# A change to a kernel

A Trainium2 kernel in Tile for eight cores. Each change is traced through the code before it is run; then its result is given, and at the end why.

## The inputs

From the reference program:

~~~python
D_MODEL = 1024
BATCH = 1
SEQ = 256
DEPTH = 1
GDN_HEADS = 8
GDN_DK = 128
GDN_DV = 128
GDN_CONV = 4
GDN_CHUNK = 64
NSA_HEADS = 8
NSA_GROUPS = 2
NSA_DH = 128
CMP_BLOCK = 32
CMP_STRIDE = 16
CMP_HIDDEN = 256
SEL_BLOCK = 64
SEL_TOPN = 16
WINDOW = 512
NSA_Q_BLOCK = 32
FORCE_BONUS = 1000.0
REL_BUCKETS = 32
REL_MAX_DIST = 1024
FFN_HIDDEN = ((8 * D_MODEL + 3 * 256 - 1) // (3 * 256)) * 256
NORM_EPS = 1e-6
GDN_QK_W = GDN_HEADS * GDN_DK
GDN_V_W = GDN_HEADS * GDN_DV
NSA_W = NSA_HEADS * NSA_DH
NSA_KV_W = NSA_GROUPS * NSA_DH
IN_SPLITS = (GDN_QK_W, GDN_QK_W, GDN_V_W, GDN_V_W, GDN_HEADS, GDN_HEADS,
             NSA_W, 6 * NSA_KV_W, 3 * NSA_HEADS, 2 * D_MODEL)
IN_WIDTH = sum(IN_SPLITS)
kernel_name = "hybrid_gdn_nsa_gated_merge_swiglu"
_drawn_inputs = setup_float32
def setup_float32(seed: int = 0) -> dict:
    key = jax.random.key(0)
    ks = jax.random.split(key, 21)
    L = DEPTH
    f32 = jnp.float32
    def nrm(k, shape, scale):
        return jax.random.normal(k, shape, f32) * scale
    dt = jnp.exp(jax.random.uniform(ks[5], (L, GDN_HEADS), f32, math.log(1e-3), math.log(1e-1)))
    return {
        "x": nrm(ks[0], (BATCH, SEQ, D_MODEL), 1.0),
        "norm1_w": 1.0 + nrm(ks[1], (L, D_MODEL), 0.02),
        "w_in": nrm(ks[2], (L, D_MODEL, IN_WIDTH), D_MODEL ** -0.5),
        "conv_w": nrm(ks[3], (L, GDN_CONV, 2 * GDN_QK_W + GDN_V_W), GDN_CONV ** -0.5),
        "a_log": jnp.log(jax.random.uniform(ks[4], (L, GDN_HEADS), f32, 1.0, 16.0)),
        "dt_bias": dt + jnp.log(-jnp.expm1(-dt)),
        "gdn_norm_w": 1.0 + nrm(ks[6], (L, GDN_DV), 0.02),
        "cmp_pe": nrm(ks[7], (L, 2, CMP_BLOCK, NSA_DH), 0.02),
        "cmp_w1": nrm(ks[8], (L, 2, CMP_BLOCK * NSA_DH, CMP_HIDDEN), (CMP_BLOCK * NSA_DH) ** -0.5),
        "cmp_w2": nrm(ks[9], (L, 2, CMP_HIDDEN, NSA_DH), CMP_HIDDEN ** -0.5),
        "q_norm_w": 1.0 + nrm(ks[10], (L, NSA_DH), 0.02),
        "k_norm_w": 1.0 + nrm(ks[11], (L, 3, NSA_DH), 0.02),
        "rel_bias": nrm(ks[12], (REL_BUCKETS, NSA_HEADS), 0.5),
        "w_proj_a": nrm(ks[13], (L, GDN_V_W, D_MODEL), GDN_V_W ** -0.5),
        "w_proj_b": nrm(ks[14], (L, NSA_W, D_MODEL), NSA_W ** -0.5),
        "w_out": nrm(ks[15], (L, D_MODEL, D_MODEL), D_MODEL ** -0.5),
        "norm2_w": 1.0 + nrm(ks[16], (L, D_MODEL), 0.02),
        "w_gate": nrm(ks[17], (L, D_MODEL, FFN_HIDDEN), D_MODEL ** -0.5),
        "w_up": nrm(ks[18], (L, D_MODEL, FFN_HIDDEN), D_MODEL ** -0.5),
        "w_down": nrm(ks[19], (L, FFN_HIDDEN, D_MODEL), FFN_HIDDEN ** -0.5),
    }
def setup_float32(seed=0):
    import zlib
    import numpy as np
    out = dict(_drawn_inputs(seed))
    spreads = {}
    factors = {'norm1_w': 4.28,
     'gdn_norm_w': 8.0,
     'cmp_pe': 43.521,
     'q_norm_w': 8.0,
     'k_norm_w': 8.0,
     'norm2_w': 13.517,
     'rel_bias': 4.98}
    for name, (base, spread) in spreads.items():
        noise = np.random.default_rng([zlib.crc32(name.encode()), seed]).standard_normal(out[name].shape)
        drawn = base * np.exp(spread * noise) if base else spread * noise
        out[name] = jnp.asarray(drawn.astype(out[name].dtype))
    for name, factor in factors.items():
        out[name] = (out[name] * factor).astype(out[name].dtype)
    return out
def setup_inputs():
    return {k: jnp.asarray(v).astype(jnp.bfloat16) for k, v in setup_float32(0).items()}
~~~

## The kernel

This version passes the check below. Parts that the changes do not touch are left out, as marked.

~~~python
import numpy as np
import ml_dtypes
import concourse.bass as bass
import concourse.tile as tile
from concourse import mybir
AF = mybir.ActivationFunctionType
OP = mybir.AluOpType
AX = mybir.AxisListType
F32 = mybir.dt.float32
BF = mybir.dt.bfloat16
NEG = -1e30
EPS = 1e-6
GROUPS = [list(range(8))]
BUCKET_EDGES = [16, 21, 27, 35, 46, 59, 77, 99, 128, 166, 216]
def input_shard_spec():
# ... lines 16 to 24 left out
        "w_proj_b": (None, None, ax),
        "w_out": (None, None, ax),
        "w_gate": (None, None, ax),
        "w_up": (None, None, ax),
        "w_down": (None, ax, None),
# ... lines 30 to 36 stand in the diff
            return f
# ... lines 38 to 44 stand in the diff
    i = np.arange(128)
    ident = np.eye(128)
    anti = np.eye(128)[::-1]
    upper = (i[:, None] <= i[None]).astype(np.float64)
    mask_lo = np.where(i[:, None] > i[None], 0.0, NEG)
# ... lines 50 to 53 left out
    m32 = blk(32) & ~blk(8)
# ... lines 55 to 58 left out
    mlo8 = np.where(m8 & (i[:, None] > i[None]), 0.0, NEG)
    big = np.concatenate([anti, upper, mask_lo, mask_up, mlo8, m32, m128, valid], 1)
    dist = 255 - np.arange(512)
    d = np.maximum(dist, 0)
    buck = np.where(d < 16, d, 15 + sum((d >= e).astype(np.int64) for e in BUCKET_EDGES))
    oh = (np.arange(32)[:, None] == buck[None]) & (dist >= 0)[None]
    gm = np.where(dist >= 0, 0.0, NEG)[None]
    return [a.astype(np.float32).astype(ml_dtypes.bfloat16) for a in (ident, big, np.concatenate([oh, gm], 0))]
def kernel(tc, ins, outs):
    nc = tc.nc
    V, S, T, G, SY = (_InOrder(tc, e) for e in (nc.vector, nc.scalar, nc.tensor, nc.gpsimd, nc.sync))
# ... lines 70 to 73 left out
    with (
        tc.sbuf_pool(name="sb", bufs=1) as sb,
        tc.sbuf_pool(name="wk", bufs=2) as wk,
        tc.psum_pool(name="ps", bufs=1) as ps,
    ):
        def t_(shape, dt, name):
            return sb.tile(shape, dt, name=name)
        def pg(name, dt=F32, n=512):
# ... lines 82 to 97 stand in the diff
        ident = t_([128, 128], BF, "ident")
        x = [t_([128, 1024], BF, f"x{a}") for a in range(2)]
        va = t_([8, 128], BF, "va")
        ohs = t_([33, 512], BF, "ohs")
        relb = t_([33, 1], BF, "relb")
# ... lines 103 to 109 left out
        vb = t_([21, 128], BF, "vb")
        wkv = t_([128, 8, 2, 128], BF, "wkv")
        wcr = t_([128, 8, 128], BF, "wcr")
        cw2 = t_([128, 2, 2, 128], BF, "cw2")
        wnq = t_([128, 8, 128], BF, "wnq")
        cw1 = [t_([128, 8, 256], BF, f"cw1{h}") for h in range(2)]
        hk = t_([128, 384], BF, "hk")
        gdram = nc.dram_tensor("gdram", [1, 512], BF)
        grow = t_([1, 512], BF, "grow")
        c1src = ins["cmp_w1"][0, 0].rearrange("(r p) c -> p r c", p=128)
        def wload(tile_ap, off, n=128):
            SY.dma_start(out=tile_ap, in_=w_in[0, :, bass.ds(off, n)].rearrange("(k p) c -> p k c", p=128))
        SY.dma_start(out=ident[:], in_=id_d[:])
        S.dma_start(out=x[0][:], in_=ins["x"][0, 0:128, :])
        S.dma_start(out=x[1][:], in_=ins["x"][0, 128:256, :])
        SY.dma_start(out=va[:], in_=ins["norm1_w"][:, :].rearrange("o (k p) -> (o k) p", p=128))
        S.preload_act_table_set("natural_log_exp_and_others")
        spid = nc.sync.partition_id()
        G.dma_start(out=hp2[:, 0:1], in_=ins["a_log"][:, :].to_broadcast([128, 1]))
        G.dma_start(out=hp2[:, 1:2], in_=ins["dt_bias"][:, :].to_broadcast([128, 1]))
        wload(wk_[:], spid * 128 + 1024)
        SY.dma_start(
            out=vc_[:],
            in_=ins["conv_w"][0].rearrange("t (s c) -> t s c", s=3)[:, :, bass.ds(spid * 128, 128)],
# ... lines 134 to 137 left out
        SY.dma_start(out=relb[0:32, :], in_=ins["rel_bias"][:, :])
# ... lines 139 to 144 left out
        SY.dma_start(out=vb[5:21, :], in_=ins["cmp_pe"][0, 0])
        SY.dma_start(out=vb[0:1, :], in_=ins["gdn_norm_w"][:, :])
        SY.dma_start(out=vb[1:2, :], in_=ins["norm2_w"][:, :])
        SY.dma_start(out=vb[2:3, :], in_=ins["q_norm_w"][:, :])
        SY.dma_start(out=vb[3:4, :], in_=ins["k_norm_w"][0, 0:1, :])
        wload(wcr[:], (spid % 4) // 2 * 256 + (spid // 4) * 128 + 5136)
        SY.dma_start(out=cw1[0][:], in_=c1src[:, 0:8, :])
        SY.dma_start(out=cw1[1][:], in_=c1src[:, 8:16, :])
        def loads_b():
            SY.dma_start(out=gdram[:, :], in_=grow[:])
            wload(wnq[:], spid * 128 + 4112)
            SY.dma_start(out=cw2[:], in_=ins["cmp_w2"][0].rearrange("v (j p) d -> p v j d", p=128))
            SY.dma_start(out=hk[:], in_=bass.AP(gdram[:, :].tensor, 0, [[1, 128], [1, 384]]))
        wz = t_([128, 512], BF, "wz")
        V.memset(wz[:], 0.0)
        ones32 = t_([128, 128], F32, "ones32")
# ... lines 161 to 169 stand in the diff
        for nm_ in "kqv":
            pad = t_([128, 260], BF, "pad" + nm_)
            V.memset(pad[:, 0:3], 0.0)
            pads.append(pad)
        V.memset(relb[32:33, :], 1.0)
        id32 = t_([128, 128], F32, "id32")
        V.tensor_copy(id32[:], ident[:])
        anti = cb[:, 0:128]
        mlo = cb[:, 256:384]
        mup = cb[:, 384:512]
        mlo8 = cb[:, 512:640]
        m32 = cb[:, 640:768]
        m128 = cb[:, 768:896]
        valid = cb[:, 896:898]
        def rsqrt(out_ap, in_ap, n):
            G.tensor_tensor(out=out_ap, in0=in_ap, in1=mhalf[0:in_ap.shape[0], 0:n], op=OP.pow)
# ... lines 186 to 190 left out
        vat = pn("vat", BF, 1024)
        T.transpose(vat[:, 0:8], va[:], ident[0:8, 0:8])
# ... lines 193 to 197 left out
        S.activation(junk0[:], x[0][:], AF.Square, accum_out=ssx[:, 0:1])
        S.activation(junk1[:], x[1][:], AF.Square, accum_out=ssx[:, 1:2])
        hT = t_([128, 8, 256], BF, "hT")
        xps = [pn("xp", BF, 1024) for _ in range(3)]
# ... lines 202 to 212 left out
        rstd = t_([128, 2], F32, "rstd")
# ... lines 214 to 231 left out
        up32 = t_([128, 128], F32, "up32")
        G.tensor_copy(up32[:], cb[:, 128:256])
        hTh = t_([128, 8, 128], BF, "hTh")
        rstdh = t_([128, 1], F32, "rstdh")
# ... lines 236 to 240 left out
        def proj(w, part=None, pp=None):
            pp = pn("pp") if pp is None else pp
            ks = korder if part is None else korder[4 * part:4 * part + 4]
            for k in ks:
                T.matmul(pp[:, 0:256], lhsT=w[:, k, :], rhs=hT[:, k, :], start=(k == korder[0]), stop=(k == korder[-1]))
            return pp if part == 0 else pp[:, 0:256]
        warm(5)
        ppk = proj(wk_)
# ... lines 249 to 255 left out
        T.matmul(rbp[:, 0:256], lhsT=ones32[:], rhs=drs[:].rearrange("p a c -> p (a c)"), start=True, stop=True)
        abf = t_([128, 2, 48], F32, "abf")
        V.tensor_tensor(abf[:], abv, rstd[:].unsqueeze(2).to_broadcast([128, 2, 48]), OP.mult)
        za = t_([128, 2], F32, "za")
        V.tensor_scalar(za[:], abf[:, :, bass.ds(vpid, 1)].rearrange("p a o -> p (a o)"), hp2[:, 1:2], None, OP.add)
# ... lines 261 to 264 left out
        V.tensor_tensor(pads[0][:, 3:259], ppk, rbc[:], OP.mult)
        nega = t_([128, 1], F32, "nega")
        S.activation(nega[:], hp2[:, 0:1], AF.Exp)
        ez = t_([128, 2], F32, "ez")
        S.activation(ez[:], nab[:], AF.Exp)
        lz = t_([128, 2], F32, "lz")
        S.activation(lz[:], ez[:], AF.Ln, bias=1.0)
        S.preload_act_table_set("exp_and_others")
        kqT = t_([128, 2, 256], BF, "kqT")
        v2T = t_([128, 256], BF, "v2T")
        def conv(pad, tap0):
            cp = pg("cp")
            for i in range(4):
                T.matmul(cp[:, 0:256], lhsT=cdg[:, tap0 + i, :], rhs=pad[:, i:i + 256], start=(i == 0), stop=(i == 3))
            return cp[:, 0:256]
        def silu2(cp, out_ap, nm):
            th = wk.tile([128, 256], F32, name="th" + nm, tag="th", bufs=3)
            S.activation(th[:], cp, AF.Tanh, scale=0.5)
            V.scalar_tensor_tensor(out_ap, th[:], 1.0, cp, OP.add, OP.mult)
        cpk = conv(pads[0], 4)
# ... lines 285 to 299 stand in the diff
        V.tensor_copy(gsel[:, :, 1:4], abf[:, :, bass.ds(vpid * 3 + 24, 3)])
        silu2(cpk, kqT[:, 0, :], "k")
        cpq = conv(pads[1], 0)
        kkp = pn("kkp")
        kkv = kkp[:].rearrange("p (s c i) -> p c s i", c=2, s=2)
        for c in range(2):
            T.matmul(kkv[:, c, 0, :], lhsT=kqT[:, 0, c * 128:(c + 1) * 128], rhs=kqT[:, 0, c * 128:(c + 1) * 128], start=True, stop=True)
        sqkq = t_([128, 2, 256], BF, "sqkq")
        V.tensor_tensor(sqkq[:, 0, :], kqT[:, 0, :], kqT[:, 0, :], OP.mult)
        ssp = pn("ssp")
        for c in range(2):
            T.matmul(ssp[:, c:c + 1], lhsT=sqkq[:, 0, c * 128:(c + 1) * 128], rhs=ones1[:], start=True, stop=True)
# ... lines 312 to 321 stand in the diff
        sg = t_([128, 2, 4], F32, "sg")
        ssk = t_([128, 2], F32, "ssk")
        rks = t_([128, 2], F32, "rks")
# ... lines 325 to 335 stand in the diff
        V.tensor_tensor(arow[:], sg[:, :, 0], rks[:], OP.mult)
        rsqrt(rk[:], ssk[:], 2)
        Am = t_([128, 2, 128], BF, "Am")
        A8 = t_([128, 2, 128], BF, "A8")
        A32 = t_([128, 2, 128], BF, "A32")
# ... lines 341 to 343 left out
        gp = pn("gp")
        T.matmul(gp[0:1, :], lhsT=relb[:], rhs=ohs[:], start=True, stop=True)
        ppv = proj(wv_, 0)
        thq = wk.tile([128, 256], F32, name="thq", tag="th", bufs=3)
        S.activation(thq[:], cpq, AF.Tanh, scale=0.5)
        S.copy(grow[:], gp[0:1, :])
        loads_b()
        for c in range(2):
            V.scalar_tensor_tensor(A8[:, c, :], kkv[:, c, 0, :], arow[:, c:c + 1], dlo8[:, c, :], OP.mult, OP.mult)
            T.transpose(ntps[c][:, 0:128], A8[:, c, :], ident[:])
            if c == 0:
                ppv = proj(wv_, 1, ppv)
# ... lines 356 to 361 stand in the diff
        nsc1 = t_([128, 1], F32, "nsc1")
        Pm = t_([128, 2, 128], BF, "Pm")
        kdec = t_([128, 128], BF, "kdec")
        rv = t_([128, 2, 128], BF, "rv")
        eq = t_([128, 2], F32, "eq")
        vec = t_([128, 21], F32, "vec")
        gw2 = t_([128, 1], F32, "gw2")
        zs = t_([128, 2, 128], F32, "zs")
        wgz = t_([128, 8, 128], BF, "wgz")
# ... lines 371 to 377 left out
        def gate(ap):
            G.memset(ap, 0.0)
        def loads_kv():
            gate(wgz[0:1, 0, 0:1])
            wload(wgz[:], spid * 128 + 3072)
            wload(wmg[:, :, 0, :], spid * 128 + 6696)
        def loads_cmp():
            gate(wmg[0:1, 0, 1, 0:1])
            wload(wmg[:, :, 1, :], spid * 128 + 7720)
            SY.dma_start(out=wpb[:], in_=ins["w_proj_b"][0].rearrange("(p k) c -> p k c", k=8))
            SY.dma_start(out=wpa[:], in_=ins["w_proj_a"][0].rearrange("(p k) c -> p k c", k=8))
            SY.dma_start(out=wot[:], in_=ins["w_out"][0].rearrange("(p k) c -> p k c", k=8))
            SY.dma_start(out=wfg[:], in_=ins["w_gate"][0].rearrange("(k p) c -> p k c", p=128))
        def loads_ffn2():
            gate(wfu[0:1, 0, 0:1])
            SY.dma_start(out=wfu[:], in_=ins["w_up"][0].rearrange("(k p) c -> p k c", p=128))
            SY.dma_start(out=wfd[:, 0:2, :], in_=ins["w_down"][0, 0:256, :].rearrange("(k p) c -> p k c", p=128))
            SY.dma_start(out=wfd[0:96, 2, :], in_=ins["w_down"][0, 256:352, :])
        ya = [t_([128, 128], BF, f"ya{c}") for c in range(2)]
        eva = [t_([128, 8, 128], BF, f"eva{c}") for c in range(2)]
        yb = [t_([128, 128], BF, f"yb{c}") for c in range(2)]
        evb = [t_([128, 8, 128], BF, f"evb{c}") for c in range(2)]
        ft = [0]
        def ftile(n=128):
            ft[0] += 1
            return wk.tile([128, n], BF, name=f"f{ft[0]}", tag=f"f{n}", bufs=14)
        def cp_(c, out_ap, in_ap, scale=None):
            if c == 0:
                if scale is None:
                    V.tensor_copy(out_ap, in_ap)
                else:
                    V.tensor_scalar(out_ap, in_ap, scale, None, OP.mult)
            elif scale is None:
                S.copy(out_ap, in_ap)
            else:
                S.activation(out_ap, in_ap, AF.Copy, scale=scale)
        def gdn():
            N = [A8[:, c, :] for c in range(2)]
# ... lines 416 to 428 stand in the diff
                Y.append(y)
                yield
            for c in range(2):
                p = pg("r2")
                n2t, n2 = n2s[c][:, 0:128], n2s[c][:, 128:256]
                y1 = Y[c][:, 0:128]
                T.matmul(p[:, 256:384], lhsT=n2, rhs=n2t, start=True, stop=True)
                T.matmul(p[:, 0:256], lhsT=ident[:], rhs=Y[c][:], start=True, stop=False)
                T.matmul(p[:, 0:128], lhsT=n2t, rhs=y1, start=False, stop=False)
                T.matmul(p[:, 128:256], lhsT=y1, rhs=n2t, start=False, stop=True)
# ... lines 439 to 445 stand in the diff
                y2 = Y2[c]
                T.matmul(p[:, 0:256], lhsT=ident[:], rhs=y2[:, 0:256], start=True, stop=False)
                T.matmul(p[:, 0:128], lhsT=y2[:, 256:384], rhs=y2[:, 0:128], start=False, stop=False)
                T.matmul(p[:, 128:256], lhsT=y2[:, 0:128], rhs=y2[:, 256:384], start=False, stop=True)
                xx = ftile(256)
                cp_(c, xx[:], p[:, 0:256])
                X.append(xx)
                yield
            ns, Y3, X2 = [], [], []
            for c in range(2):
                p = pg("r4")
                xt = X[c][:, 128:256]
                T.matmul(p[:, 0:128], lhsT=xt, rhs=A32[:, c, :], start=True, stop=True)
                T.matmul(p[:, 128:256], lhsT=A32[:, c, :], rhs=xt, start=True, stop=True)
# ... lines 460 to 462 left out
                if c == 0:
                    G.tensor_tensor(brk[:], sg[:, :, 0], rk[:], OP.mult)
                    G.tensor_scalar(hbrk[:], brk[:], 0.5, None, OP.mult)
                    for cc_ in range(2):
                        G.tensor_tensor(A128[:, cc_, :], Am[:, cc_, :], m128, OP.mult)
                yield
            for c in range(2):
# ... lines 470 to 472 left out
                T.matmul(p[:, 0:256], lhsT=ident[:], rhs=X[c][:], start=True, stop=False)
                T.matmul(p[:, 0:128], lhsT=nt, rhs=X[c][:, 0:128], start=False, stop=False)
                T.matmul(p[:, 128:256], lhsT=X[c][:, 0:128], rhs=nt, start=False, stop=True)
# ... lines 476 to 480 left out
            T.transpose(tkp[:, 0:128], kqT[:, 0, 0:128], ident[:])
            for c in range(2):
                T.transpose(tkp[:, (1 + c) * 128:(2 + c) * 128], v2T[:, c * 128:(c + 1) * 128], ident[:])
# ... lines 484 to 557 left out
                j2 = wk.tile([128, 128], BF, name="junko", tag="junko")
# ... lines 559 to 570 left out
            V.scalar_tensor_tensor(w1[:], ksp[:, 0:128], nsc1[:, 0:1], rv[:, 1, :], OP.mult, OP.add)
            qsp = pg("qsp")
            T.matmul(qsp[:, 0:128], lhsT=kqT[:, 1, 128:256], rhs=st[:], start=True, stop=True)
            norm_out(0, o0[:])
            S.activation(qse[:], qsp[:, 0:128], AF.Copy, scale=egc[:, 1:2])
# ... lines 576 to 581 left out
            T.matmul(o1p[:, 0:128], lhsT=Pm[:, 1, :], rhs=vn[:, 1, :], start=True, stop=True)
            o1 = t_([128, 128], F32, "o1")
            V.tensor_tensor(o1[:], o1p[:, 0:128], qse[:], OP.add)
# ... lines 585 to 588 left out
        pT = t_([128, 8, 128], BF, "pT")
        mgp = []
        sgm = t_([128, 2, 256], F32, "sgm")
        def mgates(b_):
            mp = pg("mp")
            for k in range(8):
                T.matmul(mp[:, 0:256], lhsT=wmg[:, k, b_, :], rhs=hT[:, k, :], start=(k == 0), stop=(k == 7))
            mgp.append(mp)
        def mgates2(b_):
            mr = wk.tile([128, 256], F32, name="mr", tag="mr")
            V.tensor_tensor(mr[:], mgp[b_][:, 0:256], rbc[:], OP.mult)
            mt = wk.tile([128, 256], F32, name="mt", tag="mt")
            S.activation(mt[:], mr[:], AF.Tanh, scale=0.5)
            G.tensor_scalar(sgm[:, b_, :], mt[:], 0.5, 0.5, OP.mult, OP.add)
        def nsa():
            kvp = pn("kvp")
            def kvmm(ks):
                for k in ks:
# ... lines 607 to 760 stand in the diff
                for j in range(2):
                    T.matmul(kcp[0:15, v_ * 128:(v_ + 1) * 128], lhsT=hs[:, v_, j, :], rhs=cw2[:, v_, j, :], start=(j == 0), stop=(j == 1))
# ... lines 763 to 852 stand in the diff
        for a in range(2):
            G.tensor_copy(xs[:, a, :], x[a][:, bass.ds(gpid * 128, 128)])
        S.preload_act_table_set("silu_and_others")
        mx = [t_([128, 128], BF, f"mx{c}") for c in range(2)]
# ... lines 857 to 869 left out
        def mstage(t):
            mp = pn("mstage")
            for b_, (wt, ev) in enumerate(((wpb, evb), (wpa, eva))):
                for k in range(8):
                    T.matmul(mp[:, (1 - b_) * 128:(2 - b_) * 128], lhsT=wt[:, k, :], rhs=ev[t][:, k, :], start=(k == 0), stop=(k == 7))
            tm = wk.tile([128, 2, 128], F32, name="tm", tag="tm")
            V.tensor_tensor(tm[:], mp[:, 0:256].rearrange("p (b c) -> p b c", b=2), sgm[:, :, t * 128:(t + 1) * 128], OP.mult)
            V.tensor_tensor(mx[t][:], tm[:, 0, :], tm[:, 1, :], OP.add)
            exchange(f"mx{t}", evm[t][:], mx[t][:], *AGP)
        def xstage(t):
            xp_ = pg("x2p")
            T.matmul(xp_[:, 0:128], lhsT=xs[:, t, :], rhs=ident[:], start=True, stop=False)
            for k in range(8):
                T.matmul(xp_[:, 0:128], lhsT=wot[:, k, :], rhs=evm[t][:, k, :], start=False, stop=(k == 7))
            V.tensor_scalar(h2[t][:], xp_[:, 0:128], vec[:, 1:2], None, OP.mult)
            exchange(f"h2{t}", evh[t][:], h2[t][:])
            sq2 = wk.tile([128, 128], BF, name="sq2", tag="sq2")
            S.activation(sq2[:], xp_[:, 0:128], AF.Square)
            V.tensor_copy(x2b[t][:], xp_[:, 0:128])
            T.matmul(xp_[:, 128:129], lhsT=sq2[:], rhs=ones1[:], start=True, stop=True)
# ... lines 890 to 955 left out
~~~

## The check

Each version is built for the chip and then run in the instruction-level simulator with its race detector on. The run must end, and the outputs must be finite and agree with the reference within bounds. A version can fail by a data race, a semaphore race, a deadlock, NaN or inf, wrong values, a read of memory that it has not written, or a refusal by the build. The simulator fills memory that was never written with NaN and refuses most reads of bytes that still belong to an earlier tile. Tile gives a tile its slot at its first write; tiles of one tag take their slots in the order in which the code first writes them, while other ready work may be reordered; a deadlock over slots is found when the kernel is built.

## Change 1, to the kernel above

~~~diff
--- before.py
+++ after.py
@@ -30,7 +30,16 @@
     }
 class _InOrder:
     def __init__(self, tc, eng):
-        self._tc, self._eng = tc, eng
+        self._tc, self._eng, self._last = tc, eng, None
+    def pin(self, ins):
+        if self._last is not None:
+            self._tc.add_manual_dep(
+                ins,
+                self._last.name,
+                mybir.DependencyInfo(mybir.DependencyClass.NoSync, mybir.DependencyReason.DATA),
+                reason="program order",
+            )
+        self._last = ins
     def __getattr__(self, name):
         f = getattr(self._eng, name)
         if name == "partition_id":
@@ -38,7 +47,7 @@
         def call(*a, **k):
             r = f(*a, **k)
             if r is not None and hasattr(r, "ins"):
-                self._tc.keep_in_program_order(r)
+                self.pin(r.ins)
             return r
         return call
 def _consts():
@@ -82,16 +91,21 @@
             return ps.tile([128, n], dt, name=name, tag="g", bufs=4)
         def pn(name, dt=F32, n=512):
             return ps.tile([128, n], dt, name=name, tag="n", bufs=4)
+        def send(cc, dst, src, recv, mode, pattern, sizes):
+            inc = cc.remote_dma_broadcast_einops(dst, src, remote_sem=recv, sizes=sizes, **{mode: pattern})
+            trig = next(i for i in reversed(nc.cur_bb.bb.instructions) if "RemoteDMABroadcast" in type(i).__name__ or "Broadcast" in type(i).__name__)
+            G.pin(trig)
+            return inc
         def exchange(name, dst, src, mode="repeat", pattern="R p f -> S p R f", sizes=None):
             with tc.collective(replica_groups=GROUPS, shared_outs=[dst], sems=1, stream=name) as cc:
                 (recv,) = cc.sems
-                inc = cc.remote_dma_broadcast_einops(dst, src, remote_sem=recv, sizes=sizes, **{mode: pattern})
+                inc = send(cc, dst, src, recv, mode, pattern, sizes)
                 cc.wait_inc(recv, inc, acquire=[dst])
         def exchange2(name, pairs, pattern, sizes):
             dsts = [d for d, _ in pairs]
             with tc.collective(replica_groups=GROUPS, shared_outs=dsts, sems=1, stream=name) as cc:
                 (recv,) = cc.sems
-                inc = sum(cc.remote_dma_broadcast_einops(d, p, remote_sem=recv, sizes=sizes, repeat=pattern) for d, p in pairs)
+                inc = sum(send(cc, d, p, recv, "repeat", pattern, sizes) for d, p in pairs)
                 cc.wait_inc(recv, inc, acquire=dsts)
         AGP = ("repeat", "R (q k) f -> S (R q) k f", {"k": 8})
         w_in = ins["w_in"]
@@ -161,9 +175,12 @@
         V.memset(ones32[:], 1.0)
         ones1 = t_([128, 1], BF, "ones1")
         V.memset(ones1[:], 1.0)
+        nones32 = t_([128, 128], F32, "nones32")
+        V.memset(nones32[:], -1.0)
         mhalf = t_([128, 8], F32, "mhalf")
         V.memset(mhalf[:], -0.5)
         vpid = nc.vector.partition_id()
+        tpid = nc.tensor.partition_id()
         gpid = nc.gpsimd.partition_id()
         G.dma_start(out=vb[4:5, :], in_=ins["k_norm_w"][0, bass.ds((gpid % 4) // 2 + 1, 1), :])
         pads = []
@@ -285,15 +302,20 @@
         sp = t_([128, 2], F32, "sp")
         V.scalar_tensor_tensor(sp[:], za[:], 0.0, lz[:], OP.max, OP.add)
         gd = t_([128, 2], F32, "gd")
-        V.tensor_scalar(gd[:], sp[:], nega[:, 0:1], -1.0, OP.mult, OP.mult)
+        V.tensor_scalar(gd[:], sp[:], nega[:, 0:1], None, OP.mult)
         gu = t_([128, 2, 128], F32, "gu")
         for c in range(2):
             V.tensor_scalar(gu[:, c, :], cb[:, 128:256], gd[:, c:c + 1], None, OP.mult)
         ppq = proj(wq_)
-        rowp = pn("rowp")
-        T.matmul(rowp[:, 0:256], lhsT=ones32[:], rhs=gu[:].rearrange("p a c -> p (a c)"), start=True, stop=True)
-        T.matmul(rowp[:, 256:258], lhsT=up32[:], rhs=gd[:], start=True, stop=True)
-        T.matmul(rowp[:, 258:260], lhsT=ones32[:], rhs=gd[:], start=True, stop=True)
+        def rows(ones, mask, nm):
+            p = pn(nm)
+            T.matmul(p[:, 0:256], lhsT=ones[:], rhs=gu[:].rearrange("p a c -> p (a c)"), start=True, stop=False)
+            for c in range(2):
+                T.matmul(p[:, c * 128:(c + 1) * 128], lhsT=ident[:], rhs=mask, start=False, stop=(c == 1))
+            return p
+        rw8 = rows(ones32, mlo8, "rw8")
+        T.matmul(rw8[:, 256:258], lhsT=up32[:], rhs=gd[:], start=True, stop=True)
+        T.matmul(rw8[:, 258:260], lhsT=ones32[:], rhs=gd[:], start=True, stop=True)
         V.tensor_tensor(pads[1][:, 3:259], ppq, rbc[:], OP.mult)
         gsel = t_([128, 2, 4], F32, "gsel")
         V.tensor_copy(gsel[:, :, 0:1], abf[:, :, bass.ds(vpid + 8, 1)])
@@ -312,10 +334,7 @@
         sgt = t_([128, 2, 4], F32, "sgt")
         S.activation(sgt[:], gsel[:], AF.Tanh, scale=0.5)
         gc = t_([128, 4], F32, "gc")
-        V.tensor_copy(gc[:], rowp[:, 256:260])
-        tlo = t_([128, 2, 128], F32, "tlo")
-        tlo8 = t_([128, 2, 128], F32, "tlo8")
-        tup = t_([128, 2, 128], F32, "tup")
+        V.tensor_scalar(gc[:], rw8[:, 256:260], -1.0, None, OP.mult)
         dlo = t_([128, 2, 128], F32, "dlo")
         dlo8 = t_([128, 2, 128], F32, "dlo8")
         dup = t_([128, 2, 128], F32, "dup")
@@ -325,11 +344,8 @@
         arow = t_([128, 2], F32, "arow")
         rk = t_([128, 2], F32, "rk")
         brk = t_([128, 2], F32, "brk")
-        def tlo_op(dst, c, mask):
-            V.scalar_tensor_tensor(dst[:, c, :], rowp[:, c * 128:(c + 1) * 128], -1.0, mask, OP.mult, OP.add)
         for c in range(2):
-            tlo_op(tlo8, c, mlo8)
-            S.activation(dlo8[:, c, :], tlo8[:, c, :], AF.Exp, bias=gc[:, c:c + 1])
+            S.activation(dlo8[:, c, :], rw8[:, c * 128:(c + 1) * 128], AF.Exp, bias=gc[:, c:c + 1])
         V.tensor_scalar(sg[:], sgt[:], 0.5, 0.5, OP.mult, OP.add)
         V.tensor_scalar(ssk[:], ssp[:, 0:2], 4 * EPS, None, OP.add)
         V.reciprocal(rks[:], ssk[:])
@@ -356,6 +372,7 @@
         V.tensor_copy(NT[:, 0, :], ntps[0][:, 0:128])
         S.copy(NT[:, 1, :], ntps[1][:, 0:128])
         ngc = t_([128, 2], F32, "ngc")
+        V.tensor_scalar(ngc[:], gc[:, 0:2], -1.0, None, OP.mult)
         egc = t_([128, 2], F32, "egc")
         ekd = t_([128, 1], F32, "ekd")
         hbrk = t_([128, 2], F32, "hbrk")
@@ -416,13 +433,12 @@
             Nt = [NT[:, c, :] for c in range(2)]
             Y, n2s, Y2, X = [], [], [], []
             for c in range(2):
-                eng = V if c == 0 else G
                 p = pg("r1")
                 T.matmul(p[:, 0:128], lhsT=N[c], rhs=Nt[c], start=True, stop=True)
                 T.matmul(p[:, 128:256], lhsT=Nt[c], rhs=N[c], start=True, stop=True)
                 y = ftile(256)
-                eng.tensor_tensor(y[:, 0:128], ident[:], N[c], OP.subtract)
-                eng.tensor_tensor(y[:, 128:256], ident[:], Nt[c], OP.subtract)
+                G.tensor_tensor(y[:, 0:128], ident[:], N[c], OP.subtract)
+                G.tensor_tensor(y[:, 128:256], ident[:], Nt[c], OP.subtract)
                 n2 = ftile(256)
                 cp_(c, n2[:], p[:, 0:256])
                 n2s.append(n2)
@@ -439,7 +455,6 @@
                 y2 = ftile(384)
                 cp_(c, y2[:], p[:, 0:384])
                 Y2.append(y2)
-                G.tensor_tensor(A32[:, c, :], Am[:, c, :], m32, OP.mult)
                 yield
             for c in range(2):
                 p = pg("r3")
@@ -607,154 +622,128 @@
                     T.matmul(kvp[:, 0:256], lhsT=hTh[:, k, :], rhs=wkv[:, k, :, :].rearrange("p a c -> p (a c)"), start=(k == 0), stop=(k == 7))
             kvmm(range(4))
             V.tensor_tensor(pads[2][:, 3:259], ppv, rbc[:], OP.mult)
-            tlo_op(tlo, 0, mlo)
-            S.activation(dlo[:, 0, :], tlo[:, 0, :], AF.Exp, bias=gc[:, 0:1])
             yield
             kvmm(range(4, 8))
-            vbt = pn("vbt", BF, 1024)
-            T.transpose(vbt[:, 0:21], vb[:], ident[0:21, 0:21])
-            V.tensor_copy(vec[:], vbt[:, 0:21])
-            tlo_op(tlo, 1, mlo)
-            S.activation(dlo[:, 1, :], tlo[:, 1, :], AF.Exp, bias=gc[:, 1:2])
-            V.scalar_tensor_tensor(Am[:, 0, :], kkv[:, 0, 0, :], arow[:, 0:1], dlo[:, 0, :], OP.mult, OP.mult)
-            yield
-            crp = proj(wcr, 0)
-            V.scalar_tensor_tensor(Am[:, 1, :], kkv[:, 1, 0, :], arow[:, 1:2], dlo[:, 1, :], OP.mult, OP.mult)
             ssn = t_([128, 1], F32, "ssn")
             j3 = wk.tile([128, 128], BF, name="junkk", tag="junko")
             S.activation(j3[:], kvp[:, 0:128], AF.Square, scale=rstdh[:, 0:1], accum_out=ssn[:])
-            yield
-            crp = proj(wcr, 1, crp)
-            V.scalar_tensor_tensor(kqT[:, 1, :], thq[:], 1.0, cpq, OP.add, OP.mult)
+            rwl = rows(ones32, mlo, "rwl")
+            yield
             vk = t_([128, 1], F32, "vk")
             V.tensor_scalar(vk[:], ssn[:], 1.0 / 128, EPS, OP.mult, OP.add)
             rkn = t_([128, 1], F32, "rkn")
             rsqrt(rkn[:], vk[:], 1)
+            crp = proj(wcr, 0)
+            for c in range(2):
+                S.activation(dlo[:, c, :], rwl[:, c * 128:(c + 1) * 128], AF.Exp, bias=gc[:, c:c + 1])
+            yield
+            crp = proj(wcr, 1, crp)
+            for c in range(2):
+                V.scalar_tensor_tensor(Am[:, c, :], kkv[:, c, 0, :], arow[:, c:c + 1], dlo[:, c, :], OP.mult, OP.mult)
+                G.tensor_tensor(A32[:, c, :], Am[:, c, :], m32, OP.mult)
+            yield
+            vbt = pn("vbt", BF, 1024)
+            T.transpose(vbt[:, 0:21], vb[:], ident[0:21, 0:21])
+            V.tensor_copy(vec[:], vbt[:, 0:21])
+            kn = t_([128, 128], BF, "kn")
+            V.tensor_scalar(kn[:], kvp[:, 0:128], rkn[:, 0:1], rstdh[:, 0:1], OP.mult, OP.mult)
+            pay1 = t_([128, 256], BF, "pay1")
+            S.activation(pay1[:, 128:256], kvp[:, 128:256], AF.Copy, scale=rstdh[:, 0:1])
+            cpv = conv(pads[2], 8)
             yield
             craw = t_([128, 256], F32, "craw")
             V.tensor_tensor(craw[:], crp, rbc[:], OP.mult)
-            for c in range(2):
-                T.matmul(kkv[:, c, 1, :], lhsT=kqT[:, 0, c * 128:(c + 1) * 128], rhs=kqT[:, 1, c * 128:(c + 1) * 128], start=True, stop=True)
-            pay1 = t_([128, 256], BF, "pay1")
-            S.activation(pay1[:, 128:256], kvp[:, 128:256], AF.Copy, scale=rstdh[:, 0:1])
-            yield
-            cpv = conv(pads[2], 8)
-            yield
-            kn = t_([128, 128], BF, "kn")
-            V.tensor_scalar(kn[:], kvp[:, 0:128], rkn[:, 0:1], rstdh[:, 0:1], OP.mult, OP.mult)
             knp = pn("knp", BF, 1024)
             T.transpose(knp[:, 0:128], kn[:], ident[:])
+            thv = wk.tile([128, 256], F32, name="thv", tag="th", bufs=3)
+            S.activation(thv[:], cpv, AF.Tanh, scale=0.5)
+            yield
             rpe = t_([128, 16, 16], BF, "rpe")
             V.tensor_tensor(rpe[:], craw[:].rearrange("p (n r) -> p r n", r=16), vec[:, 5:21].unsqueeze(2).to_broadcast([128, 16, 16]), OP.add)
-            thv = wk.tile([128, 256], F32, name="thv", tag="th", bufs=3)
-            S.activation(thv[:], cpv, AF.Tanh, scale=0.5)
-            yield
-            V.tensor_scalar(pay1[:, 0:128], knp[:, 0:128], vec[:, 4:5], None, OP.mult)
+            S.activation(pay1[:, 0:128], knp[:, 0:128], AF.Copy, scale=vec[:, 4:5])
             ev1 = t_([128, 8, 256], BF, "ev1")
             exchange("kv", ev1[:], pay1[:])
             loads_kv()
-            cmpp = pn("cmpp")
-            def cmm(rs):
-                for r in rs:
-                    T.matmul(cmpp[0:16, 0:256], lhsT=rpe[:, r, :], rhs=cw1[r // 8][:, r % 8, :], start=(r == 0), stop=(r == 15))
-            cmm(range(4))
-            yield
-            V.scalar_tensor_tensor(v2T[:], thv[:], 1.0, cpv, OP.add, OP.mult)
-            cmm(range(4, 8))
-            S.activation(egc[:], gc[:, 0:2], AF.Exp)
-            S.activation(ekd[:], gc[:, 0:1], AF.Exp, bias=gc[:, 2:3], scale=-1.0)
-            yield
-            cmm(range(8, 12))
-            V.tensor_scalar(ngc[:], gc[:, 0:2], -1.0, None, OP.mult)
-            V.tensor_tensor(tup[:, 0, :], rowp[:, 0:128], mup, OP.add)
-            yield
-            cmm(range(12, 16))
-            V.tensor_tensor(tup[:, 1, :], rowp[:, 128:256], mup, OP.add)
-            S.activation(dup[:, 0, :], tup[:, 0, :], AF.Exp, bias=ngc[:, 0:1])
-            yield
-            cpart = t_([16, 256], F32, "cpart")
-            V.tensor_copy(cpart[:], cmpp[0:16, 0:256])
-            ctp = pn("ctp")
-            for j in range(2):
-                T.transpose(ctp[:, j * 16:(j + 1) * 16], cpart[:, j * 128:(j + 1) * 128], id32[0:16, 0:16])
-            S.activation(dup[:, 1, :], tup[:, 1, :], AF.Exp, bias=ngc[:, 1:2])
-            yield
-            pay2 = t_([128, 32], F32, "pay2")
-            V.tensor_copy(pay2[:], ctp[:, 0:32])
-            ev2 = t_([128, 8, 32], F32, "ev2")
-            exchange("cmp", ev2[:], pay2[:])
-            V.tensor_tensor(Pm[:, 0, :], kkv[:, 0, 1, :], dup[:, 0, :], OP.mult)
-            yield
-            V.tensor_tensor(Pm[:, 1, :], kkv[:, 1, 1, :], dup[:, 1, :], OP.mult)
-            V.scalar_tensor_tensor(nsc1[:], arow[:, 1:2], -1.0, egc[:, 1:2], OP.mult, OP.mult)
-            G.tensor_tensor(sqkq[:, 1, :], kqT[:, 1, :], kqT[:, 1, :], OP.mult)
-            G.tensor_scalar(gw2[:], vec[:, 0:1], 0.5, None, OP.mult)
-            loads_cmp()
-            yield
             qp = pn("qp")
-            zp = pn("zp")
             def tokmm(p, w, a, ks):
                 for k in ks:
                     T.matmul(p[:, a * 128:(a + 1) * 128], lhsT=hT[:, k, a * 128:(a + 1) * 128], rhs=w[:, k, :], start=(k == 0), stop=(k == 7))
+            tokmm(qp, wnq, 0, range(8))
+            yield
+            V.scalar_tensor_tensor(v2T[:], thv[:], 1.0, cpv, OP.add, OP.mult)
+            cmpp = pn("cmpp")
+            def cmm(j):
+                for r in range(16):
+                    T.matmul(cmpp[:, j * 16:(j + 1) * 16], lhsT=cw1[r // 8][:, r % 8, j * 128:(j + 1) * 128], rhs=rpe[:, r, :], start=(r == 0), stop=(r == 15))
+            cmm(0)
+            yield
+            cmm(1)
+            S.activation(egc[:], gc[:, 0:2], AF.Exp)
+            S.activation(ekd[:], gc[:, 0:1], AF.Exp, bias=gc[:, 2:3], scale=-1.0)
+            yield
+            pay2 = t_([128, 32], F32, "pay2")
+            V.tensor_copy(pay2[:], cmpp[:, 0:32])
+            ev2 = t_([128, 8, 32], F32, "ev2")
+            exchange("cmp", ev2[:], pay2[:])
+            tokmm(qp, wnq, 1, range(8))
             ssqn = t_([128, 2], F32, "ssqn")
-            for a in range(2):
-                tokmm(qp, wnq, a, range(4))
-                yield
-                tokmm(qp, wnq, a, range(4, 8))
-                if a == 1:
-                    for a_ in range(2):
-                        j4 = wk.tile([128, 128], BF, name="junkq", tag="junko")
-                        S.activation(j4[:], qp[:, a_ * 128:(a_ + 1) * 128], AF.Square, scale=rstd[:, a_:a_ + 1], accum_out=ssqn[:, a_:a_ + 1])
-                yield
-            ssq_ = pn("ssq_")
-            for c in range(2):
-                T.matmul(ssq_[:, c:1 + c], lhsT=sqkq[:, 1, c * 128:(c + 1) * 128], rhs=ones1[:], start=True, stop=True)
-            V.tensor_scalar(eq[:], ssq_[:, 0:2], 4 * EPS, EPS * 128, OP.add, OP.mult)
+            for a_ in range(2):
+                j4 = wk.tile([128, 128], BF, name="junkq", tag="junko")
+                S.activation(j4[:], qp[:, a_ * 128:(a_ + 1) * 128], AF.Square, scale=rstd[:, a_:a_ + 1], accum_out=ssqn[:, a_:a_ + 1])
+            yield
+            V.scalar_tensor_tensor(kqT[:, 1, :], thq[:], 1.0, cpq, OP.add, OP.mult)
             vq = t_([128, 2], F32, "vq")
             V.tensor_scalar(vq[:], ssqn[:], 1.0 / 128, EPS, OP.mult, OP.add)
             rq = t_([128, 2], F32, "rq")
             rsqrt(rq[:], vq[:], 2)
-            kvs = t_([128, 4, 256], BF, "kvs")
-            V.tensor_copy(kvs[:], ev1[:, bass.ds(vpid // 4 * 4, 4), :])
-            e2 = t_([128, 2, 2, 2, 16], F32, "e2")
-            G.tensor_copy(e2[:].rearrange("p v h j n -> p (v h) (j n)"), ev2[:, bass.ds(gpid // 4 * 4, 4), :])
+            loads_cmp()
+            rwu = rows(nones32, mup, "rwu")
             yield
             sq_ = t_([128, 2], F32, "sq_")
             V.scalar_tensor_tensor(sq_[:], rq[:], 128 ** -0.5, rstd[:], OP.mult, OP.mult)
             qn = t_([128, 2, 128], BF, "qn")
+            for a in range(2):
+                V.tensor_scalar(qn[:, a, :], qp[:, a * 128:(a + 1) * 128], sq_[:, a:a + 1], None, OP.mult)
+            for c in range(2):
+                T.matmul(kkv[:, c, 1, :], lhsT=kqT[:, 0, c * 128:(c + 1) * 128], rhs=kqT[:, 1, c * 128:(c + 1) * 128], start=True, stop=True)
+            for c in range(2):
+                S.activation(dup[:, c, :], rwu[:, c * 128:(c + 1) * 128], AF.Exp, bias=ngc[:, c:c + 1])
+            G.tensor_tensor(sqkq[:, 1, :], kqT[:, 1, :], kqT[:, 1, :], OP.mult)
+            G.tensor_scalar(gw2[:], vec[:, 0:1], 0.5, None, OP.mult)
+            yield
             qtp = pn("qtp", BF, 1024)
             for a in range(2):
-                V.tensor_scalar(qn[:, a, :], qp[:, a * 128:(a + 1) * 128], sq_[:, a:a + 1], None, OP.mult)
                 T.transpose(qtp[:, a * 128:(a + 1) * 128], qn[:, a, :], ident[:])
+            hid = t_([128, 2, 2, 15], F32, "hid")
+            v4 = vpid // 4 * 4
+            for v_ in range(2):
+                h0 = ev2[:, bass.ds(v4 + 2 * v_, 1), :].rearrange("p o (j n) -> p (o j) n", n=16)
+                h1 = ev2[:, bass.ds(v4 + 2 * v_ + 1, 1), :].rearrange("p o (j n) -> p (o j) n", n=16)
+                V.tensor_tensor(hid[:, v_, :, :], h0[:, :, 0:15], h1[:, :, 1:16], OP.add)
             qT = t_([128, 256], BF, "qT")
             V.tensor_scalar(qT[:], qtp[:, 0:256], vec[:, 2:3], None, OP.mult)
-            yield
+            thh = t_([128, 2, 2, 15], F32, "thh")
+            S.activation(thh[:], hid[:], AF.Tanh, scale=0.5)
+            yield
+            hs = t_([128, 2, 2, 15], BF, "hs")
+            V.scalar_tensor_tensor(hs[:].rearrange("p a b c -> p (a b c)"), thh[:].rearrange("p a b c -> p (a b c)"), 1.0, hid[:].rearrange("p a b c -> p (a b c)"), OP.add, OP.mult)
+            t4 = tpid // 4 * 4
+            def ev(w, half, kv):
+                return ev1[:, bass.ds(t4 + 2 * w + half, 1), kv * 128:(kv + 1) * 128].rearrange("p o c -> p (o c)")
             l0 = pn("l0")
-            l1 = pn("l1")
             for w in range(2):
                 o = l0[:, w * 128:(w + 1) * 128]
                 T.matmul(o, lhsT=anti, rhs=hk[:, 128:256], start=True, stop=False)
-                T.matmul(o, lhsT=qT[:, 0:128], rhs=kvs[:, 2 * w, 0:128], start=False, stop=True)
-            for w in range(2):
-                o = l1[:, w * 256:(w + 1) * 256]
-                T.matmul(o, lhsT=anti, rhs=hk[:, 0:256], start=True, stop=False)
-                T.matmul(o, lhsT=qT[:, 128:256], rhs=kvs[:, 2 * w:2 * w + 2, 0:128], start=False, stop=True)
+                T.matmul(o, lhsT=qT[:, 0:128], rhs=ev(w, 0, 0), start=False, stop=True)
             nm = t_([128, 2, 3], F32, "nm")
             V.tensor_reduce(out=nm[:, 0, 1:3], in_=l0[:, 0:256].rearrange("p (w s) -> p w s", w=2), axis=AX.X, op=OP.max, negate=True)
+            for c in range(2):
+                T.matmul(l0[:, 256 + c:257 + c], lhsT=sqkq[:, 1, c * 128:(c + 1) * 128], rhs=ones1[:], start=True, stop=True)
+            V.tensor_scalar(eq[:], l0[:, 256:258], 4 * EPS, EPS * 128, OP.add, OP.mult)
             sums = t_([128, 2, 3], F32, "sums")
             pr0 = t_([128, 2, 128], BF, "pr0")
             pr1 = t_([128, 2, 256], BF, "pr1")
             prc = t_([128, 2, 15], BF, "prc")
-            hid = t_([128, 2, 2, 15], F32, "hid")
-            V.tensor_tensor(hid[:], e2[:, :, 0, :, 0:15], e2[:, :, 1, :, 1:16], OP.add)
-            thh = t_([128, 2, 2, 15], F32, "thh")
-            S.activation(thh[:], hid[:], AF.Tanh, scale=0.5)
-            hs = t_([128, 2, 2, 15], BF, "hs")
-            V.scalar_tensor_tensor(hs[:].rearrange("p a b c -> p (a b c)"), thh[:].rearrange("p a b c -> p (a b c)"), 1.0, hid[:].rearrange("p a b c -> p (a b c)"), OP.add, OP.mult)
-            tokmm(zp, wgz, 0, range(8))
-            tokmm(zp, wgz, 1, range(8))
-            for w in range(2):
-                S.activation(pr0[:, w, :], l0[:, w * 128:(w + 1) * 128], AF.Exp, bias=nm[:, 0, 1 + w:2 + w], accum_out=sums[:, 0, 1 + w:2 + w])
             yield
             kcp = pn("kcp")
             for v_ in range(2):
@@ -763,90 +752,107 @@
             ssc = t_([15, 1], F32, "ssc")
             j5 = wk.tile([128, 128], BF, name="junkc", tag="junko")
             S.activation(j5[0:15, :], kcp[0:15, 0:128], AF.Square, scale=0.5, accum_out=ssc[:])
-            vc = t_([15, 128], BF, "vc")
-            S.activation(vc[:], kcp[0:15, 128:256], AF.Copy, scale=0.5)
-            V.tensor_reduce(out=nm[:, 1, 1:3], in_=l1[:, 0:512].rearrange("p (w s) -> p w s", w=2), axis=AX.X, op=OP.max, negate=True)
+            l1 = pn("l1")
+            for w in range(2):
+                T.matmul(l1[:, w * 256:(w + 1) * 256], lhsT=anti, rhs=hk[:, 0:256], start=True, stop=False)
+                for half in range(2):
+                    T.matmul(l1[:, w * 256 + half * 128:w * 256 + (half + 1) * 128], lhsT=qT[:, 128:256], rhs=ev(w, half, 0), start=False, stop=(half == 1))
+            for w in range(2):
+                S.activation(pr0[:, w, :], l0[:, w * 128:(w + 1) * 128], AF.Exp, bias=nm[:, 0, 1 + w:2 + w], accum_out=sums[:, 0, 1 + w:2 + w])
             vcn = t_([15, 1], F32, "vcn")
             V.tensor_scalar(vcn[:], ssc[:], 1.0 / 128, EPS, OP.mult, OP.add)
             rc = t_([15, 1], F32, "rc")
             rsqrt(rc[:], vcn[:], 1)
+            V.tensor_reduce(out=nm[:, 1, 1:3], in_=l1[:, 0:512].rearrange("p (w s) -> p w s", w=2), axis=AX.X, op=OP.max, negate=True)
+            yield
+            kcn = t_([15, 128], BF, "kcn")
+            V.tensor_scalar(kcn[:], kcp[0:15, 0:128], rc[:, 0:1], 0.5, OP.mult, OP.mult)
+            vc = t_([15, 128], BF, "vc")
+            S.activation(vc[:], kcp[0:15, 128:256], AF.Copy, scale=0.5)
             for w in range(2):
                 S.activation(pr1[:, w, :], l1[:, w * 256:(w + 1) * 256], AF.Exp, bias=nm[:, 1, 1 + w:2 + w], accum_out=sums[:, 1, 1 + w:2 + w])
-            yield
-            zr = t_([128, 2, 128], F32, "zr")
-            thz = t_([128, 2, 128], F32, "thz")
-            V.tensor_tensor(zr[:], zp[:, 0:256].rearrange("p (a c) -> p a c", a=2), rstd[:].unsqueeze(2).to_broadcast([128, 2, 128]), OP.mult)
-            S.activation(thz[:], zr[:], AF.Tanh, scale=0.5)
-            kcn = t_([15, 128], BF, "kcn")
-            V.tensor_scalar(kcn[:], kcp[0:15, 0:128], rc[:, 0:1], 0.5, OP.mult, OP.mult)
+            V.tensor_tensor(Pm[:, 0, :], kkv[:, 0, 1, :], dup[:, 0, :], OP.mult)
+            yield
             kctp = pn("kctp", BF, 1024)
             T.transpose(kctp[:, 0:15], kcn[:], ident[0:15, 0:15])
             kcT = t_([128, 15], BF, "kcT")
             V.tensor_scalar(kcT[:], kctp[:, 0:15], vec[:, 3:4], None, OP.mult)
-            V.scalar_tensor_tensor(zs[:].rearrange("p a c -> p (a c)"), thz[:].rearrange("p a c -> p (a c)"), 1.0, zr[:].rearrange("p a c -> p (a c)"), OP.add, OP.mult)
-            yield "z"
+            rsm = t_([128, 2, 3], F32, "rsm")
+            cf = t_([128, 2, 3], F32, "cf")
+            V.reciprocal(rsm[:, 0, 1:3], sums[:, 0, 1:3])
+            V.tensor_tensor(cf[:, 0, 1:3], rsm[:, 0, 1:3], sg[:, 0, 2:4], OP.mult)
+            for w in range(2):
+                V.tensor_scalar(pr0[:, w, :], pr0[:, w, :], cf[:, 0, 1 + w:2 + w], None, OP.mult)
+            yield
             lc = pn("lc")
             for a in range(2):
                 o = lc[:, 16 * a:15 + 16 * a]
                 b0 = 159 if a == 0 else 31
                 T.matmul(o, lhsT=anti, rhs=hk[:, b0:b0 + 225:16], start=True, stop=False)
                 T.matmul(o, lhsT=qT[:, a * 128:(a + 1) * 128], rhs=kcT[:], start=False, stop=True)
+            ptp = pn("ptp", BF, 1024)
+            for w in range(2):
+                T.transpose(ptp[:, w * 128:(w + 1) * 128], pr0[:, w, :], ident[:])
             V.tensor_reduce(out=nm[:, :, 0], in_=lc[:, 0:32].rearrange("p (w s) -> p w s", w=2)[:, :, 0:15], axis=AX.X, op=OP.max, negate=True)
             for a in range(2):
                 S.activation(prc[:, a, :], lc[:, 16 * a:15 + 16 * a], AF.Exp, bias=nm[:, a, 0:1], accum_out=sums[:, a, 0:1])
-            rsm = t_([128, 2, 3], F32, "rsm")
-            cf = t_([128, 2, 3], F32, "cf")
-            V.reciprocal(rsm[:, :, 1:3], sums[:, :, 1:3])
-            V.tensor_tensor(cf[:, :, 1:3], rsm[:, :, 1:3], sg[:, :, 2:4], OP.mult)
-            ptp = pn("ptp", BF, 1024)
-            for w in range(2):
-                V.tensor_scalar(pr0[:, w, :], pr0[:, w, :], cf[:, 0, 1 + w:2 + w], None, OP.mult)
-                T.transpose(ptp[:, w * 128:(w + 1) * 128], pr0[:, w, :], ident[:])
             V.tensor_copy(pT[:, 0:2, :].rearrange("p a b -> p (a b)"), ptp[:, 0:256])
-            yield
+            V.tensor_tensor(Pm[:, 1, :], kkv[:, 1, 1, :], dup[:, 1, :], OP.mult)
+            V.scalar_tensor_tensor(nsc1[:], arow[:, 1:2], -1.0, egc[:, 1:2], OP.mult, OP.mult)
+            yield
+            zp = pn("zp")
+            tokmm(zp, wgz, 0, range(8))
             V.reciprocal(rsm[:, :, 0], sums[:, :, 0])
             V.tensor_tensor(cf[:, :, 0], rsm[:, :, 0], sg[:, :, 1], OP.mult)
             V.tensor_tensor(cf[:, :, 0], cf[:, :, 0], valid, OP.mult)
+            for a in range(2):
+                V.tensor_scalar(prc[:, a, :], prc[:, a, :], cf[:, a, 0:1], None, OP.mult)
+            V.reciprocal(rsm[:, 1, 1:3], sums[:, 1, 1:3])
+            V.tensor_tensor(cf[:, 1, 1:3], rsm[:, 1, 1:3], sg[:, 1, 2:4], OP.mult)
+            yield
+            tokmm(zp, wgz, 1, range(8))
             ptc = pn("ptc", BF, 1024)
             for a in range(2):
-                V.tensor_scalar(prc[:, a, :], prc[:, a, :], cf[:, a, 0:1], None, OP.mult)
                 T.transpose(ptc[0:15, a * 128:(a + 1) * 128], prc[:, a, :], ident[:])
             S.copy(pT[0:15, 6:8, :].rearrange("p a b -> p (a b)"), ptc[0:15, 0:256])
+            for w in range(2):
+                V.tensor_scalar(pr1[:, w, :], pr1[:, w, :], cf[:, 1, 1 + w:2 + w], None, OP.mult)
+            yield
+            ybp = pn("ybp")
+            for w in range(2):
+                T.matmul(ybp[:, 0:128], lhsT=ev(w, 0, 1), rhs=pT[:, w, :], start=(w == 0), stop=False)
+            T.matmul(ybp[:, 0:128], lhsT=vc[:], rhs=pT[0:15, 6, :], start=False, stop=True)
+            V.tensor_copy(yb[0][:], ybp[:, 0:128])
             ptp = pn("ptp2", BF, 1024)
             for w in range(2):
-                V.tensor_scalar(pr1[:, w, :], pr1[:, w, :], cf[:, 1, 1 + w:2 + w], None, OP.mult)
                 for s2 in range(2):
                     T.transpose(ptp[:, (2 * w + s2) * 128:(2 * w + s2 + 1) * 128], pr1[:, w, s2 * 128:(s2 + 1) * 128], ident[:])
             S.copy(pT[:, 2:6, :].rearrange("p a b -> p (a b)"), ptp[:, 0:512])
-            yield
-            mgates(0)
-            ybp = pn("ybp")
-            for w in range(2):
-                T.matmul(ybp[:, 0:128], lhsT=kvs[:, 2 * w, 128:256], rhs=pT[:, w, :], start=(w == 0), stop=False)
-            T.matmul(ybp[:, 0:128], lhsT=vc[:], rhs=pT[0:15, 6, :], start=False, stop=True)
-            V.tensor_copy(yb[0][:], ybp[:, 0:128])
-            yield
-            mgates(1)
+            zr = t_([128, 2, 128], F32, "zr")
+            thz = t_([128, 2, 128], F32, "thz")
+            V.tensor_tensor(zr[:], zp[:, 0:256].rearrange("p (a c) -> p a c", a=2), rstd[:].unsqueeze(2).to_broadcast([128, 2, 128]), OP.mult)
+            yield
+            S.activation(thz[:], zr[:], AF.Tanh, scale=0.5)
             ybp = pn("ybp2")
             for w in range(2):
                 for s2 in range(2):
-                    T.matmul(ybp[:, 0:128], lhsT=kvs[:, 2 * w + s2, 128:256], rhs=pT[:, 2 + 2 * w + s2, :], start=(w == 0 and s2 == 0), stop=False)
+                    T.matmul(ybp[:, 0:128], lhsT=ev(w, s2, 1), rhs=pT[:, 2 + 2 * w + s2, :], start=(w == 0 and s2 == 0), stop=False)
             T.matmul(ybp[:, 0:128], lhsT=vc[:], rhs=pT[0:15, 7, :], start=False, stop=True)
             V.tensor_copy(yb[1][:], ybp[:, 0:128])
+            V.scalar_tensor_tensor(zs[:].rearrange("p a c -> p (a c)"), thz[:].rearrange("p a c -> p (a c)"), 1.0, zr[:].rearrange("p a c -> p (a c)"), OP.add, OP.mult)
+            yield
+            mgates(0)
+            yield
+            mgates(1)
             yield
         gg, nn = gdn(), nsa()
         END = object()
-        for step in range(22):
+        while next(nn, END) is not END:
             next(gg, None)
-            next(nn, None)
-        while True:
-            r = next(nn, END)
-            if r == "z":
-                next(gg, None)
-            if r is END:
-                break
-        exchange2("y0", [(eva[0][:], ya[0][:]), (evb[0][:], yb[0][:])], AGP[1], AGP[2])
-        exchange2("y1", [(eva[1][:], ya[1][:]), (evb[1][:], yb[1][:])], AGP[1], AGP[2])
+        while next(gg, END) is not END:
+            pass
+        exchange2("y0", [(evb[0][:], yb[0][:]), (eva[0][:], ya[0][:])], AGP[1], AGP[2])
+        exchange2("y1", [(evb[1][:], yb[1][:]), (eva[1][:], ya[1][:])], AGP[1], AGP[2])
         loads_ffn2()
         for b_ in range(2):
             mgates2(b_)
~~~

### Trace

1. Hunks in order.
- `_InOrder` gains `pin`, which chains each instruction to the proxy's last one by a NoSync edge. It replaces `keep_in_program_order`.
- `send` finds the broadcast just emitted and pins it on `G`. Both exchange helpers use it.
- `nones32` and `tpid` are added.
- `gd` loses its -1. `rowp` (tag "n") becomes `rw8`, and later `rwl` and `rwu`, with masks added by matmul. `tlo`, `tlo8` and `tup` go.
- `gc` takes a -1, and `dlo8` reads PSUM. `ngc` moves early.
- In gdn, both chunks' `y` run on G, and the `A32` product leaves for nsa.
- nsa is reordered: `kvs`, `e2`, `cpart`, `ctp` and `ssq_` go. `cmpp` is produced transposed, and PE reads `ev1` with a register offset.
- The driver runs nsa before gdn in each trip and drains gdn. The y exchanges list evb first.

2. Signs. Old `gd` = -sp·nega; new `gd` = sp·nega, so ones32·gu is minus the old row. Old exponent: -rowp + mask + gc. New: rw8 + mask + gc, where `V.tensor_scalar(gc[:], rw8[:, 256:260], -1.0, ...)` restores the old gc. `rwu` with `nones32` is the old rowp plus `mup`, with bias `ngc` = -gc. `ekd` uses gc[:, 2] and -gc[:, 0], unchanged in value. All three decay matrices agree.

3. Accumulation in `rows`. The first matmul starts columns 0:256. The two identity matmuls have start=False on columns whose bits are set, so they add. 0 · -1e30 is a zero, and Exp of about -1e30 is 0. Does `rw8[:, 256:258]` with start=True hurt? As the Trainium skill's PSUM page states, it clears the bank's bits but not the data. Columns 0:256 receive no later add. Closed. Each new PSUM reader is Scalar or Vector, both allowed.

4. `cmpp`. Old: [16 n, 256 c], copied, then transposed into [c, j·16+n]. New: lhsT = cw1 [128, 128 of half j], rhs = rpe [128, 16], giving [128, 16] at columns j·16. Same layout. r runs 0 to 15 inside one j, and group 0 is complete before j=1 clears the bits. `pay2` copies 32 columns.

5. `hid`. `h0` takes ev2 row v4+2v and `h1` row v4+2v+1. With v4 equal to 0 or 4, the maximum is 4+2+1 = 7 of 8. The rearrange gives [128, 2, 16], cut to 15. This equals the old `e2[:, v, 0, :, 0:15]` plus `e2[:, v, 1, :, 1:16]`.

6. `ev(w, half, kv)`. Index t4+2w+half is at most 7; columns are kv·128 to +128; the shape is [128, 128]. Old kvs row 2w+half is the same slab. Can PE read it before arrival? `cc.wait_inc(recv, inc, acquire=[dst])` marks the tile, and `mstage` already lets PE read received tiles such as `ev[t]`. The register offset on PE is new. `nc.tensor.partition_id()` gives PE its own register, and both operands remain SBUF reads along dim 1. No printed rule forbids it.

7. `l0` also holds the q-norm sums at 256:258, with start=True after the logits group has ended. Only bits clear, so `pr0` in the next step still reads intact logits. `l1`: one 256-column start, then two 128-column adds, then the next w restarts.

8. Numbering nsa steps by yields gives n1 to n24, with g_k run after n_k. Slots of tag "n" (four), with `kkp` live until n18:
- n1: kkp, ppv, kvp.
- n2: kkp, kvp, rwl.
- n3: crp makes four, with ppv already read in n1.
- n5: vbt; rwl was last read by the dlo Exps of n3, so kkp, kvp, crp, vbt.
- n6: knp comes after `craw` read crp and after kn and pay1 read kvp.
- n7 to n11: kkp, qp, then cmpp, then rwu.
- n13: qtp. n14: l0. n15: kkp, l0, kcp, l1 are four, with qtp read in n13.
- n17: l1 and kcp are done.
- n18: kkp, lc, ptp.
- n21: zp, ybp, ptp2, with ptc read in n20.

No first write waits on a reader that needs a later PE instruction.

9. Tag "g" (four). `cpq` is now read late, in n11. `cpv` is live from n5 to n8. The gdn rounds r1 to r3 visibly read each tile in the step that fills it, so two spare slots suffice. mp0 is taken at n23, before g23, leaving three for the gdn tail. There, `ksp` is read by `w1` before `qsp` is filled, and `qsp` is read by `qse` before `o1p`. Some tail lines are left out.

10. Tag "th" has three bufs and the tiles thk, thq and thv. Late `thq` blocks nothing. "junko" tiles die with their instruction.

11. Producers against gdn readers, in code order.
- A32: written n4, read at r4 (g7, g8).
- Am for A128: n4, read at g8.
- v2T: n8, read by the `tkp` transposes after r5, which ends at g10.
- egc and ekd were step 9 and remain n9, with gdn one trip later than before relative to nsa.
- zs: n22. In the old order it was written in the step yielding "z", and only one gdn call followed, the 23rd. New g23 follows n23. Closed.
- eq: old step 19, now n14.

12. Later than before: Pm chunk 0 moves from old step 13 to n16, Pm chunk 1 and nsc1 from 14 to n18, and kqT[:, 1] from 4 to n11. Could gdn read them sooner? The old order only guarantees use at g14 or later for Pm 0. Five visible doubling rounds take g1 to g10, further solve work precedes the state pass, and visible uses of `nsc1`, `Pm[:, 1]` and `kqT[:, 1, 128:256]` stand near the end with `norm_out`. The first read of Pm 0 lies in left-out lines 484 to 557, so it cannot be settled here. Nothing printed shows an early read.

13. `y` on G for both chunks: ident, A8 and NT are all SBUF, so G may read them. `A32` on G: Am and m32 are SBUF. `hbrk` and `brk` follow in order. `S.activation(pay1[:, 0:128], knp...)` reads bf16 PSUM and writes SBUF, which is allowed.

14. `pin`. `ins` is the later instruction, given with the earlier one's name; edges run backwards in trace order, so no cycle forms on one engine. The broadcast is pinned on G after `kv`'s preceding work. Its input `pay1` comes from S instructions earlier in code. Later G work such as `gate(wgz...)` merely follows. `loads_cmp` now follows the cmp trigger, and nothing before that trigger needs its tiles. For the y exchanges, the triggers come after all gdn G work. The recv semaphore is still one per exchange, and the sum over pairs is order-free.

15. `wgz` gated in n7, used in n19; `wmg` halves gated in n7 and n11, used in n23 and n24; `wnq` loaded in `loads_b`. All are written first in code. SBUF shrinks: 3 KiB of t-tiles, kvs, e2 and cpart go, against 512 bytes for nones32.

16. Weighing. Values, slots and bounds close in every printed line. The riskiest new access is PE's register-offset read of `ev1`, closed by `cc.wait_inc(..., acquire=[dst])` and the index limit 7. What remains is the unseen first read of Pm 0 in gdn, and the tail's three slots. The forecast is a pass.

Verdict before the run: it passes the check (chance of passing: 77 in 100).

### Result

The version passed the check.

## Why change 1 passed

A near version read memory that it had not written, or went out of bounds:

~~~text
concourse.bass_interp.WorkerFailure: Worker process crashed during simulation: 1 (exit code 1), 2 (exit code 1), 3 (exit code 1), 4 (exit code 1), 5 (exit code 1), 6 (exit code 1), 8 (exit code 1)
Worker 1 raised RuntimeError: Attempt to read data for sbuf tensor eq_418 (id: 91) accessed memory that's uninitialized
(The other workers' errors are in this exception's `raised`, and on stderr.)
~~~

From that version to this one:

~~~diff
--- before.py
+++ after.py
@@ -738,4 +738,7 @@
             nm = t_([128, 2, 3], F32, "nm")
             V.tensor_reduce(out=nm[:, 0, 1:3], in_=l0[:, 0:256].rearrange("p (w s) -> p w s", w=2), axis=AX.X, op=OP.max, negate=True)
+            for c in range(2):
+                T.matmul(l0[:, 256 + c:257 + c], lhsT=sqkq[:, 1, c * 128:(c + 1) * 128], rhs=ones1[:], start=True, stop=True)
+            V.tensor_scalar(eq[:], l0[:, 256:258], 4 * EPS, EPS * 128, OP.add, OP.mult)
             sums = t_([128, 2, 3], F32, "sums")
             pr0 = t_([128, 2, 128], BF, "pr0")
@@ -831,8 +834,4 @@
             yield
             S.activation(thz[:], zr[:], AF.Tanh, scale=0.5)
-            ssq_ = pn("ssq_")
-            for c in range(2):
-                T.matmul(ssq_[:, c:1 + c], lhsT=sqkq[:, 1, c * 128:(c + 1) * 128], rhs=ones1[:], start=True, stop=True)
-            V.tensor_scalar(eq[:], ssq_[:, 0:2], 4 * EPS, EPS * 128, OP.add, OP.mult)
             ybp = pn("ybp2")
             for w in range(2):
~~~

The place that broke in the near version is `eq`. `nsa()` writes it and `gdn()` reads it in left-out lines, and only the interleaving of the two generators puts the write first in code order. Tile records a dependency on an earlier write; a read issued before the only write has nothing to wait for.

In the passing kernel `eq` was written in the 19th `nsa` step. There each trip ran `next(gg, None)` before `next(nn, None)`, so its readers lie in `gdn` call 20 or later. The changed driver runs `nsa` first, and `V.tensor_scalar(eq[:], l0[:, 256:258], 4 * EPS, EPS * 128, OP.add, OP.mult)` stands in step 14, before `gdn` call 14. That is ahead of every reader.

The near version wrote `eq` from `ssq_` after `S.activation(thz[:], zr[:], AF.Tanh, scale=0.5)`, in step 22. The message names `eq_418` as uninitialized, so a reader comes in call 21 or earlier; with the old bound, call 20 or 21.

The new place reuses `l0` columns 256 and 257. `start=True` clears that bank's written-bits, not its data (the Trainium skill's PSUM page), and no later matmul adds to the logits.

On a chip. No chip run of this version is shown, and a pass in the simulator leaves that open.

The trace in hindsight. The forecast was right. Step 11 decided it with "eq: old step 19, now n14", and the near run confirms that place matters; step 16 ranked the PE read of `ev1` as riskier.

False words: step 11, "Am for A128: n4, read at g8"; the `c == 0` branch of r4 puts it at g7, still after n4. Step 15, "wmg halves gated in n7 and n11"; `loads_kv` gates only `wgz`, and the first `wmg` half is loaded ungated in n7.

Step 12 rested on left-out lines 484 to 557, and step 9's tail and step 11's r5 end partly on left-out lines. The pass settles the open doubts about `Pm` chunk 0 in the simulator and about the tail's slots at the build.

When two interleaved generators are reordered or the order of their calls is swapped, number the steps and check that each tile one writes and the other reads is still written before its first reader's call; where the old version passed and the reader keeps its step in its own generator, the old order gives a lower bound on that call even where the reader is not printed.
